# A change to a kernel

A Trainium2 kernel in Tile. Each change is traced through the code before it is run; then its result is given, and at the end why.

## The inputs

From the reference program:

~~~python
D_MODEL = 1024
BATCH = 1
SEQ = 512
DEPTH = 1
DEC_BATCH = 1
DEC_SEQ = 1024
PAST_LEN = 128
GRID_W = 64
HGRN_HEADS = 4
HGRN_DK = 128
HGRN_DV = 128
HGRN_WIDTH = HGRN_HEADS * HGRN_DV
CHUNK = 64
NA_HEADS = 8
NA_DH = 64
NA_WIDTH = NA_HEADS * NA_DH
NA_KH_MAX = 8
NA_KW = 16
NA_QBLK = 16
NA_KBAND = 32
D_FF = 2816
EPS = 1e-6
IN_COLS = 5 * HGRN_WIDTH + 3 * NA_WIDTH
SPLITS = [HGRN_WIDTH, 2 * HGRN_WIDTH, 3 * HGRN_WIDTH, 4 * HGRN_WIDTH, 5 * HGRN_WIDTH,
          5 * HGRN_WIDTH + NA_WIDTH, 5 * HGRN_WIDTH + 2 * NA_WIDTH]
kernel_name = "hymba_hgrn2_natten_encoder"
_drawn_inputs = setup_inputs
def setup_inputs(seed: int = 0) -> dict:
    key = jax.random.key(seed)
    ks = jax.random.split(key, 14)
    n = jax.random.normal
    return {
        "x_prompt": n(ks[0], (BATCH, SEQ, D_MODEL), jnp.float32),
        "x_sample": n(ks[1], (DEC_BATCH, DEC_SEQ, D_MODEL), jnp.float32),
        "norm_mix_w": 1.0 + 0.1 * n(ks[2], (DEPTH, D_MODEL), jnp.float32),
        "w_in": n(ks[3], (DEPTH, D_MODEL, IN_COLS), jnp.float32) * D_MODEL ** -0.5,
        "hgrn_lb": 0.5 * n(ks[4], (DEPTH + 1, 2, HGRN_WIDTH), jnp.float32),
        "hgrn_gnorm_w": 1.0 + 0.1 * n(ks[5], (DEPTH, HGRN_DV), jnp.float32),
        "na_q_norm_w": 1.0 + 0.1 * n(ks[6], (DEPTH, NA_DH), jnp.float32),
        "na_k_norm_w": 1.0 + 0.1 * n(ks[7], (DEPTH, NA_DH), jnp.float32),
        "na_rpb": 0.1 * n(ks[8], (DEPTH, NA_HEADS, 2 * NA_KH_MAX - 1, 2 * NA_KW - 1), jnp.float32),
        "w_out": n(ks[9], (DEPTH, D_MODEL, D_MODEL), jnp.float32) * D_MODEL ** -0.5,
        "norm_ffn_w": 1.0 + 0.1 * n(ks[10], (DEPTH, D_MODEL), jnp.float32),
        "w_gate": n(ks[11], (DEPTH, D_MODEL, D_FF), jnp.float32) * D_MODEL ** -0.5,
        "w_up": n(ks[12], (DEPTH, D_MODEL, D_FF), jnp.float32) * D_MODEL ** -0.5,
        "w_down": n(ks[13], (DEPTH, D_FF, D_MODEL), jnp.float32) * D_FF ** -0.5,
    }
def setup_inputs(seed=0):
    import zlib
    import numpy as np
    out = dict(_drawn_inputs(seed))
    spreads = {}
    factors = {'hgrn_lb': 2.724, 'na_q_norm_w': 4.978, 'na_k_norm_w': 5.375, 'na_rpb': 5.641}
    for name, (base, spread) in spreads.items():
        noise = np.random.default_rng([zlib.crc32(name.encode()), seed]).standard_normal(out[name].shape)
        drawn = base * np.exp(spread * noise) if base else spread * noise
        out[name] = __import__('jax').numpy.asarray(drawn.astype(out[name].dtype))
    for name, factor in factors.items():
        out[name] = (out[name] * factor).astype(out[name].dtype)
    return out
~~~

## The kernel

This version passes the check below. Parts that the changes do not touch are left out, as marked.

~~~python
from contextlib import ExitStack
import concourse.bass as bass
import concourse.tile as tile
from concourse import mybir
from concourse.masks import make_identity
from concourse._compat import with_exitstack
F32 = mybir.dt.float32
F32R = mybir.dt.float32r
I32 = mybir.dt.int32
U8 = mybir.dt.uint8
AF = mybir.ActivationFunctionType
ALU = mybir.AluOpType
AX = mybir.AxisListType
PSUM = bass.MemoryType.PSUM
D = 1024
NK = D // 128
HD = 4
NAH = 8
DFF = 2816
NFF = DFF // 128
EPS = 1e-6
LEVELS = [1, 2, 4, 8, 16, 32, 64]
BANDS = [0, 8, 24, 32]
CTYPE = [0, 1, 1, 2]
NEG = 1e30
NP = NFF // 2
ASIDE = ["A11", "A12", "A22", "S1", "S2", "S3", "S4"]
def cap(ap, off, dims):
    return bass.AP(tensor=ap.tensor, offset=ap.offset + off,
                   ap=[list(ap.ap[0])] + [list(d) for d in dims])
def dap(ap, off, dims):
    return bass.AP(tensor=ap.tensor, offset=ap.offset + off, ap=[list(d) for d in dims])
# ... lines 33 to 45 stand in the diff
        return stack.enter_context(tc.tile_pool(name=name, bufs=1, reuse_waits="tile", **kw))
    cst = new_pool(ctx, "cst")
    main = new_pool(ctx, "main")
    pls = {"main": main}
    pd = new_pool(ctx, "pd", space=PSUM)
    pm = new_pool(ctx, "pm", space=PSUM)
    def dense_ps():
        return pd.tile([128, 512], F32, tag="pd", bufs=4, name="pd")
    def mix_ps():
        return pm.tile([128, 512], F32, tag="pm", bufs=4, name="pm")
    ident = cst.tile([128, 128], F32, name="ident")
    make_identity(nc, ident)
    dram = {}
    for b in "sp":
        for c in range(3, 8):
            dram[b, c] = tc.dram_tile([T[b], 512], F32, name=f"pj_{b}{c}")
        for n in range(8):
# ... lines 63 to 69 stand in the diff
        v, h, a = tmp[:, 0, :n], tmp[:, 1, :n], tmp[:, 2, :n]
        dve.tensor_scalar(out=v, in0=ss, scalar1=scale, scalar2=EPS, op0=ALU.mult, op1=ALU.add)
        dve.tensor_scalar(out=dst.bitcast(I32), in0=v.bitcast(I32), scalar1=-0.5,
                          scalar2=float(0x5F3759DF), op0=ALU.mult, op1=ALU.add)
        dve.tensor_scalar(out=h, in0=v, scalar1=-0.5, scalar2=None, op0=ALU.mult)
        for _ in range(3):
            dve.tensor_tensor(out=a, in0=dst, in1=dst, op=ALU.mult)
            dve.tensor_tensor(out=a, in0=a, in1=h, op=ALU.mult)
            dve.scalar_tensor_tensor(out=dst, in0=a, scalar=1.5, in1=dst, op0=ALU.add,
                                     op1=ALU.mult)
    def act_tiles(name, where="actM"):
        return [pls[where].tile([128, NK, 512], F32R, tag="actT", bufs=2, name=f"{name}{i}")
                for i in range(2)]
    def load_w(src, shape):
        s = main.tile([128, 1024], F32, tag="wst", bufs=2, name="wst")
        w = main.tile([128, 2, 1024], F32R, tag="w", bufs=5, name="w")
        ld.dma_start(out=s.rearrange("p (a b) -> p a b", a=shape[0]), in_=src)
        act.copy(out=w[:, 0, :], in_=s)
        dve.tensor_tensor(out=w[:, 1, :], in0=s, in1=f32(w[:, 0, :]), op=ALU.subtract)
        return w
    def norm_t(load, wrow, pl, tag, bufs, sink, after=None, lag=1):
        x = load()
        yield
        sm = cst.tile([128, 6], F32, tag="nsm", bufs=4, name="nsm")
        v, h, a, y = (sm[:, i:i + 1] for i in range(2, 6))
        xn = [pl.tile([128, 512], F32, tag=tag, bufs=bufs, name="xn") for _ in range(2)]
        for g in range(2):
            act.activation(out=xn[g], in_=x[:, g * 512:g * 512 + 512], func=AF.Square,
                           scale=1.0 / 32, accum_out=sm[:, g:g + 1])
        dve.scalar_tensor_tensor(out=v, in0=sm[:, 0:1], scalar=EPS, in1=sm[:, 1:2], op0=ALU.add,
                                 op1=ALU.add)
        dve.tensor_scalar(out=y.bitcast(I32), in0=v.bitcast(I32), scalar1=-0.5,
                          scalar2=float(0x5F3759DF), op0=ALU.mult, op1=ALU.add)
        dve.tensor_scalar(out=h, in0=v, scalar1=-0.5, scalar2=None, op0=ALU.mult)
        for _ in range(3):
            dve.scalar_tensor_tensor(out=a, in0=y, scalar=h, in1=y, op0=ALU.mult, op1=ALU.mult)
            dve.scalar_tensor_tensor(out=y, in0=a, scalar=1.5, in1=y, op0=ALU.add, op1=ALU.mult)
        for g in range(2):
            gs = slice(g * 512, g * 512 + 512)
            dve.scalar_tensor_tensor(out=xn[g], in0=x[:, gs], scalar=y, in1=wrow[:, gs],
                                     op0=ALU.mult, op1=ALU.mult)
        for _ in range(lag):
            yield
        for g in range(2):
            ps = mix_ps()
            for k in range(4):
                pe.transpose(ps[:, k * 128:k * 128 + 128], xn[g][:, k * 128:k * 128 + 128], ident)
            hi, lo = sink(g)
            pv = ps.rearrange("p (k t) -> p k t", k=4)
            last = act.copy(out=hi, in_=pv)
            if lo is not None:
                dve.tensor_tensor(out=lo, in0=pv, in1=f32(hi), op=ALU.subtract)
        if after is not None:
            after(last)
    def to_tiles(hT, t):
        return lambda g: [hT[i][:, g * 4:g * 4 + 4, t * 128:t * 128 + 128] for i in range(2)]
    def mm_nat(xT, ts, ws, done):
        pss = {}
        for s, slot in enumerate(ws):
            w = slot.rearrange("p h (k c) -> p h k c", k=2)
            for t in ts:
# ... lines 131 to 133 left out
                for j in range(2):
# ... lines 135 to 138 left out
                    pe.matmul(ps, lhsT=xl, rhs=w[:, 0, j, :], start=False, stop=k == NK - 1)
# ... lines 140 to 142 left out
    def mm_tr(ps, xT, w, t0=0, n=512):
        wv = w.rearrange("p h (k c) -> p h k c", k=NK)
        ts = slice(t0, t0 + n)
        for k in range(NK):
            xh, xl = xT[0][:, k, ts], xT[1][:, k, ts]
            pe.matmul(ps[:, ts], lhsT=wv[:, 0, k, :], rhs=xh, start=k == 0, stop=False)
            pe.matmul(ps[:, ts], lhsT=wv[:, 0, k, :], rhs=xl, start=False, stop=False)
            pe.matmul(ps[:, ts], lhsT=wv[:, 1, k, :], rhs=xh, start=False, stop=k == NK - 1)
# ... lines 151 to 153 left out
    active, queue = [], []
    def micro():
        while True:
            while queue and len(active) < mix["window"] and queue[0][0]():
                active.append(queue.pop(0)[1]())
# ... lines 159 to 161 left out
            try:
                next(g)
            except StopIteration:
                continue
            active.append(g)
# ... lines 167 to 173 left out
    norms = {}
    def need(*keys):
        for k in keys:
            for _ in norms[k]:
                pass
    def finish():
        while micro():
            pass
    def set_mix(rate, window):
        def f():
            mix.update(rate=rate, window=window)
        return f
    def always():
        return True
    def w_nat(w, c0):
        return [lambda kk=kk: load_w(
            w[kk * 256:(kk + 1) * 256, c0:c0 + 512].rearrange("(k p) c -> p k c", p=128), (2, 512))
            for kk in range(4)]
    def w_tr(w, c0):
        return [lambda: load_w(w[:, c0:c0 + 128].rearrange("(k p) c -> p k c", p=128), (8, 128))]
# ... lines 194 to 206 stand in the diff
    def hgrn_units(b, h, hTs):
        H = T[b] // 512
        last = 4 * H - 1
        keep = []
        carry = {}
        sc = {}
        def gates(u, ps, i, g):
            pl = pls["hg_" + b]
            if i == 0:
                while hgn["made"] - hgn["used"] >= 2:
                    micro()
# ... lines 218 to 229 stand in the diff
                              scalar2=c1[:, j:j + 1], op0=ALU.mult, op1=ALU.add)
        def half_mix(u, q, F):
            pl = pls["hg_" + b]
            KK = pl.tile([128, 2, 512], F32, tag="KK", bufs=2, name="KK")
            QQ = pl.tile([128, 2, 512], F32, tag="QQ", bufs=3, name="QQ")
            act.activation(out=KK, in_=F, func=AF.Copy, scale=-1.0, bias=1.0)
            dve.tensor_tensor(out=QQ[:, 0, :], in0=F[:, 1, :], in1=q, op=ALU.mult)
            dve.tensor_tensor(out=QQ[:, 1, :], in0=F[:, 0, :], in1=q, op=ALU.mult)
            ks = pl.tile([128, 512], F32, tag="khat", bufs=4, name="ks")
            dve.tensor_tensor(out=ks, in0=KK[:, 0, :], in1=KK[:, 1, :], op=ALU.add)
            def khat(hh):
                kh = pl.tile([128, 512], F32, tag="khat", bufs=4, name="kh")
                act.copy(out=cap(kh, 0, [[2 * hh, 256 // hh], [hh, 2], [1, hh]]),
                         in_=cap(KK, 0, [[2 * hh, 256 // hh], [512 + hh, 2], [1, hh]]))
# ... lines 244 to 255 left out
            def placed(n, src, other):
                for i in range(0, 128, n):
                    j = i ^ n if other else i
                    act.copy(out=A[i:i + n, :, j:j + n],
                             in_=src[i:i + n].rearrange("p (c t) -> p c t", c=4))
            yield
            ps = blocks(32, ks, lambda o: q[:, o:o + 32])
            act.copy(out=A0, in_=ps[:, :128])
            yield
            tot = F
            for li, hh in enumerate(LEVELS):
# ... lines 267 to 273 left out
                kk = cap(KK, 0, [[512 + hh, 2], [2 * hh, nb], [1, hh]])
                dve.tensor_tensor(out=kk, in0=kk, in1=cap(tot, 1, [[n - 1, 2], [2, nb], [0, hh]]),
                                  op=ALU.mult)
# ... lines 277 to 280 left out
                dve.tensor_tensor(out=nt, in0=cap(tot, 0, [[n, 2], [2, nb]]),
                                  in1=cap(tot, 1, [[n, 2], [2, nb]]), op=ALU.mult)
                qb = cap(QQ, 0, [[2 * hh, nb], [1, hh]])
                dve.tensor_tensor(out=qb, in0=qb, in1=cap(tot, n + 1, [[2, nb], [0, hh]]),
                                  op=ALU.mult)
                qf = cap(QQ, 512 + hh, [[2 * hh, nb], [1, hh]])
                dve.tensor_tensor(out=qf, in0=qf, in1=cap(tot, 0, [[2, nb], [0, hh]]),
                                  op=ALU.mult)
# ... lines 289 to 299 left out
                yield
            v = pl.tile([128, 4, 128], F32, tag="v", bufs=3, name="v")
            c0 = h * 128
            ld.dma_start(out=v, in_=dram[b, 3][u * 512:u * 512 + 512, c0:c0 + 128]
# ... lines 304 to 306 left out
            given = [[c for c in range(4) if 4 * u + c != (last, 0)[d]] for d in range(2)]
            span = [slice(g[0] * 128, g[-1] * 128 + 128) for g in given]
            for d in range(2):
# ... lines 310 to 313 left out
                act.copy(out=Kn[:, d, span[d]], in_=ps[:, span[d]])
            yield
            for d in range(2):
# ... lines 317 to 320 left out
                U.append(ps)
            if u < H - 1:
                Ub = pl.tile([128, 512], F32, tag="Ub", bufs=1, name="Ub")
                act.copy(out=Ub[:, span[1]], in_=U[1][:, span[1]])
                U[1] = Ub
            def state(d, g, uc):
# ... lines 327 to 330 left out
                before = carry.get((d, prev))
                if before is None:
                    act.copy(out=out, in_=Un)
                else:
                    dve.scalar_tensor_tensor(out=out, in0=before,
                                             scalar=tot_[:, d, prev % 4:prev % 4 + 1], in1=Un,
                                             op0=ALU.mult, op1=ALU.add)
# ... lines 338 to 340 left out
            for c in range(4):
                g = 4 * u + c + 1
                if g > last:
# ... lines 344 to 363 left out
        def out_half(u):
# ... lines 365 to 386 left out
            sq = pl.tile([128, 512], F32, tag="tmp", bufs=2, name="sq")
            sm = pl.tile([128, 5, 4], F32, tag="hsm", bufs=2, name="sm")
# ... lines 389 to 392 left out
            on = pl.tile([128, 4, 128], F32, tag="on", bufs=1, name="on")
# ... lines 394 to 414 left out
    def na_jobs(b):
        pl = pls["na_" + b]
        H = T[b] // 512
# ... lines 418 to 436 left out
        def squares(p, i):
            for u in range(H):
                sq = pl.tile([128, 512], F32, tag="D", bufs=2, name="sq")
# ... lines 440 to 453 left out
            dd = pl.tile([128, 4, 2, 64], F32, tag="D", bufs=2, name="dd")
# ... lines 455 to 486 left out
        def biases(p, u):
            for hh in range(2):
                bt = bias[u, hh] if H == 2 else \
                    pl.tile([128, 3, nk], F32, tag="bias", bufs=4, name="bias")
                for r in range(8):
                    row = u * 8 + r
# ... lines 493 to 507 left out
        tiles = [(p, u, j) for p in range(4) for u in range(H) for j in range(4)]
        def step(n):
# ... lines 510 to 566 left out
                    S["on"] = pl.tile([128, 512], F32, tag="on", bufs=1, name="on")
# ... lines 568 to 571 left out
            if n < len(tiles):
                p, u, j = tiles[n]
                S["pr", n] = []
                for hh in range(2):
# ... lines 576 to 578 left out
                    dve.tensor_tensor_reduce(out=pr, in0=ps, in1=S["b", p, u, hh][:, CTYPE[j], :],
                                             scale=1.0, scalar=3e38, op0=ALU.add, op1=ALU.min,
                                             accum_out=s3[:, 0:1])
                    act.activation(out=pr, in_=pr, func=AF.Exp, scale=-1.0, bias=s3[:, 0:1],
                                   accum_out=s3[:, 1:2])
# ... lines 584 to 592 left out
            def f():
                for g in fs:
                    g()
# ... lines 596 to 611 left out
        def between(p, k):
            q = p + 1
            if H == 2:
                if k == 0:
                    yield job(scaled, p, 1, 0)
                    if p:
                        yield both(job(biases, p, 1), job(values, p, 2))
                if k == 1:
                    yield both(job(queries, p, 1), *([job(raws, q)] if q < 4 else []))
                    if p:
                        yield job(values, p, 3)
                if q == 4:
                    return
                if k == 2:
                    yield job(squares, q, 1)
                    yield job(squares, q, 0)
                if k == 3:
                    yield both(job(root, q), job(scaled, q, 0, 1))
                if k == 4:
                    yield both(job(keys, q, 0), job(scaled, q, 1, 1))
                    yield job(biases, q, 0)
                if k == 5:
                    yield both(job(keys, q, 1), job(scaled, q, 0, 0))
                if k == 6:
                    yield both(job(queries, q, 0), job(values, q, 0))
                if k == 7:
                    yield job(values, q, 1)
# ... lines 639 to 641 left out
            if k == 0:
                yield both(job(raws, q), job(biases, q, 0))
                yield both(job(squares, q, 1), *[job(values, q, j) for j in range(4)])
            if k == 1:
                yield job(squares, q, 0)
                yield both(job(root, q), job(scaled, q, 0, 1))
            if k == 2:
                yield both(job(keys, q, 0), job(scaled, q, 0, 0))
            if k == 3:
                yield job(queries, q, 0)
        def stream():
            for f in first():
                f()
                yield
            for n in range(len(tiles) + 2):
                step(n)
                yield
                if n < len(tiles):
                    for f in between(n // (4 * H), n % (4 * H)):
                        f()
                        yield
        queue.append((always, stream))
    def drive(units, ahead=2):
        ready = {}
        def load(i):
            if i < len(units) and i not in ready:
                ready[i] = [f() for f in units[i][0]]
        for i, (_, run, before, after) in enumerate(units):
            for a in range(ahead + 1 if i else 1):
                load(i + a)
            if before is not None:
                before()
            run(ready[i])
            if after is not None:
                after()
    c1 = cst.tile([128, 8], F32, name="c1")
    c2 = cst.tile([128, 8], F32, name="c2")
    gw = cst.tile([128, 128], F32, name="gw")
    qkw = cst.tile([128, 128], F32, name="qkw")
    mk = cst.tile([128, 160], U8, name="mk")
    def constants(pl):
        mf = pl.tile([128, 160], F32, name="mf")
        act.dma_start(out=mf, in_=masks)
        dve.tensor_copy(out=mk, in_=mf)
        lb = pl.tile([128, 2, 8], F32, name="lb")
        act.dma_start(out=lb, in_=lbw.rearrange("l d (h p) -> p l (d h)", p=128))
        mx = pl.tile([128, 8], F32, name="mx")
        dve.tensor_tensor(out=mx, in0=lb[:, 0, :], in1=lb[:, 1, :], op=ALU.max)
        for i in range(2):
            dve.tensor_tensor(out=lb[:, i, :], in0=lb[:, i, :], in1=mx, op=ALU.subtract)
        act.activation(out=lb, in_=lb, func=AF.Exp)
        dve.tensor_tensor(out=mx, in0=lb[:, 0, :], in1=lb[:, 1, :], op=ALU.add)
        dve.reciprocal(out=mx, in_=mx)
        dve.tensor_tensor(out=mx, in0=lb[:, 0, :], in1=mx, op=ALU.mult)
        dve.tensor_scalar(out=c1, in0=mx, scalar1=0.5, scalar2=0.5, op0=ALU.mult, op1=ALU.add)
        dve.tensor_scalar(out=c2, in0=mx, scalar1=-0.5, scalar2=0.5, op0=ALU.mult, op1=ALU.add)
        act.dma_start(out=gw, in_=dap(gnw, 0, [[0, 128], [1, 128]]))
        dve.tensor_scalar(out=gw, in0=gw, scalar1=0.25, scalar2=None, op0=ALU.mult)
        act.dma_start(out=qkw[:, 0:64], in_=dap(qnw, 0, [[0, 128], [1, 64]]))
        act.dma_start(out=qkw[:, 64:128], in_=dap(knw, 0, [[0, 128], [1, 64]]))
        dve.tensor_scalar(out=qkw[:, 0:64], in0=qkw[:, 0:64], scalar1=-0.125, scalar2=None,
                          op0=ALU.mult)
        rp = pl.tile([120, 31], F32, name="rp")
        act.dma_start(out=rp, in_=rpb[0].rearrange("h a b -> (h a) b"))
        dve.tensor_scalar(out=rp, in0=rp, scalar1=-1.0, scalar2=None, op0=ALU.mult)
        st.dma_start(out=rpbn_d, in_=rp)
        neg = pl.tile([128, 1440], F32, name="neg")
        pool.memset(neg, NEG)
        act.dma_start(
            out=bias_d.rearrange("t c h r w -> (t c h r w)").rearrange("(p f) -> p f", p=128),
            in_=neg)
        runs = [(0, range(8, 16), 0, 7), (1, range(16), 0, 7), (2, range(9), 8, 7)]
        runs += [(0, [c], 0, 15 - c) for c in range(8)]
        runs += [(2, [c], 16, 15 - c) for c in range(9, 16)]
        for ct, cs, off, dc in runs:
            st.dma_start(
                out=dap(bias_d, (ct * 16 + cs[0]) * 3840 + off,
                        [[32, 120], [3841, len(cs)], [1, 16]]),
                in_=dap(rpbn_d, dc, [[31, 120], [0, len(cs)], [1, 16]]))
    hT = {}
    stack_m = ExitStack()
    pls["actM"] = new_pool(stack_m, "actM")
    actB = ExitStack()
    pls["actB"] = new_pool(actB, "actB")
    stacks = {}
    warm = cst.tile([128, 1], F32, name="warm")
    pool.memset(warm, 0.0)
# ... lines 729 to 774 stand in the diff
        return [w_nat(w_in, 512 * c), in_nat_unit(b, c, hT, groups or by_four(b), between), None,
                None]
    def head_units(b):
        return [[[w_tr(w_in, c * 512 + h * 128)[0] for c in range(3)], hgrn_units(b, h, hT),
                 None, None] for h in range(HD)]
    def open_pool(name, side="right"):
        def f():
            stacks[name] = ExitStack()
            pls[name] = new_pool(stacks[name], name, side=side)
        return f
    def close_pool(name):
        stacks[name].close()
    def chain(*fs):
        def f():
            for g in fs:
# ... lines 790 to 798 stand in the diff
        for u, w in where:
            a = act_tiles(f"o{b}{u}", w)
            for k in range(8):
                s = pls[pl].tile([128, 1024 if tag == "wst" else 512], F32, tag=tag, bufs=bufs,
                                 name="ost")[:, :512]
                st.dma_start(out=s, in_=dram[b, "o", k][:, u * 512:u * 512 + 512])
                act.copy(out=a[0][:, k, :], in_=s)
                dve.tensor_tensor(out=a[1][:, k, :], in0=s, in1=f32(a[0][:, k, :]),
                                  op=ALU.subtract)
            oT[b].append(a)
    def load_x(b):
        xs[b] = []
        for t in range(T[b] // 128):
            x = pls["x1_" + b].tile([128, D], F32, tag="x1", bufs=T[b] // 128, name="x1")
            ld.dma_start(out=x, in_=X[b][t * 128:t * 128 + 128, :])
            xs[b].append(x)
    def out_units(b, where):
        def unit(g):
            def run(ws):
                if g == 0:
                    wrow = pls["xn_" + b].tile([128, D], F32, name="wrow2")
                    act.dma_start(out=wrow, in_=dap(nfw, 0, [[0, 128], [1, D]]))
                    xs[b, "w"] = wrow
                def done(t, ps):
                    x = xs[b][t][:, g * 512:g * 512 + 512]
                    dve.tensor_tensor(out=x, in0=ps, in1=x, op=ALU.add)
                    st.dma_start(out=x1_d[b][t * 128:t * 128 + 128, g * 512:g * 512 + 512], in_=x)
# ... lines 826 to 828 left out
                if g == 1:
                    t0 = T[b] // 128 - 4
                    groups = groups[:-1] + [[t0], [t0 + 1], [t0 + 2], [t0 + 3]]
                for ts in groups:
                    mm_nat(oT[b], ts, ws, done)
            return run
        return [[w_nat(w_out, g * 512), unit(g), None, None] for g in range(2)]
    xs, h2, gate, araw = {}, {}, {}, {}
    def norm2(b, t, where):
        u = t // 4
        if t % 4 == 0:
            if b == "p":
                h2[b, u] = act_tiles(f"h2{b}{u}", where[u])
            else:
                if u == 0:
                    for k in ((1, 1), (0, 0), (1, 0), (0, 1)):
                        araw[k] = pls["araw"].tile([128, 4, 512], F32, name="a%d%d" % k)
                h2[b, u] = [araw[u, g] for g in range(2)]
        sink = to_tiles(h2[b, u], t % 4) if b == "p" else \
            lambda g: (h2[b, u][g][:, :, t % 4 * 128:t % 4 * 128 + 128], None)
        if t >= 2:
            need(("2", b, t - 2))
        g = norm_t(lambda: xs[b][t], xs[b, "w"], pls["xn_" + b], "xn", 4, sink, lag=5)
        next(g)
        next(g)
        norms["2", b, t] = g
        active.insert(0, g)
        if b == "s" and t == 5:
            need(("2", b, 3))
            gate.update(gate_s())
            gate["start"]()
    def gate_units_p():
        us, first, pair = [], [], []
        def gu(f):
            def run(ws):
                fp = pls["ffn_p"]
                pg, pu = dense_ps(), dense_ps()
                if f == 0:
                    for i in range(2):
                        need(*[("2", "p", 2 * i + j) for j in range(2)])
# ... lines 869 to 874 left out
                dve_th = pls["xn_p"].tile([128, 512], F32, tag="xn", bufs=4, name="th")
                act.activation(out=dve_th, in_=pg, func=AF.Tanh, scale=0.5)
                dve.scalar_tensor_tensor(out=gt, in0=dve_th, scalar=1.0, in1=pg, op0=ALU.add,
                                         op1=ALU.mult)
                dve.scalar_tensor_tensor(out=gt, in0=gt, scalar=0.5, in1=pu, op0=ALU.mult,
                                         op1=ALU.mult)
                pair.append(gt)
# ... lines 882 to 887 left out
        for f in range(NFF):
            us.append([w_tr(w_g, f * 128) + w_tr(w_u, f * 128), gu(f), None, None])
        return us
    def store_g(j, c0, n, A, pl):
# ... lines 892 to 894 left out
        pool.tensor_tensor(out=S["S3"], in0=A["A11"], in1=A["A21"], op=ALU.subtract)
        pool.tensor_tensor(out=S["S2"], in0=S["S1"], in1=A["A11"], op=ALU.subtract)
        pool.tensor_tensor(out=S["S4"], in0=A["A12"], in1=S["S2"], op=ALU.subtract)
        for k in ASIDE:
            (act if k in ("A11", "A22") else st).dma_start(out=g_d[k][j][:, c0:c0 + n],
                                                           in_={**A, **S}[k])
    def split(dst, src):
        act.copy(out=dst[0], in_=src)
        dve.tensor_tensor(out=dst[1], in0=src, in1=f32(dst[0]), op=ALU.subtract)
    def three(ps, l, r, start, stop, more=False):
        for i, (a, b_) in enumerate(((0, 0), (0, 1), (1, 0))):
            pe.matmul(ps, lhsT=l[a], rhs=r[b_], start=start and i == 0, stop=stop and i == 2,
                      skip_group_check=more)
    def gate_s():
# ... lines 909 to 921 left out
        def fill(name, src, ts=slice(0, 512), step=1):
# ... lines 923 to 979 left out
        ps = {}
# ... lines 981 to 983 left out
        def start():
            place("A11", "x1_s")
            fill("A11", raw[0, 0])
            ahead(2)
            place("A12", "actR1")
            fill("A12", raw[0, 1])
            ahead(4)
            place("A22", "actR1")
# ... lines 992 to 1005 left out
        def run():
# ... lines 1007 to 1044 left out
            ev = pls["ev1"]
            def tmp(tag, n):
                return ev.tile([128, 512], F32, tag=tag, bufs=n, name=tag)
# ... lines 1048 to 1083 left out
            for j, w, n in order[14:]:
# ... lines 1085 to 1103 left out
                elif n == "P3":
                    taken(w, "A12", p, s[2, w])
                    if w == 1:
                        store_g(j, 0, 512, G, ev)
        return {"start": start, "run": run}
    def down_all():
        pl = pls["ph2"]
        Q = 6
        ret = {n: [pl.tile([128, 512], F32, name=f"{n}_{j}") for j in range(NP)]
# ... lines 1113 to 1115 left out
        def wd(n, j, out):
            r, c = int(n[1]) - 1, int(n[2]) - 1
            ld.dma_start(out=out, in_=w_d[(2 * j + r) * 128:(2 * j + r) * 128 + 128,
                                          c * 512:c * 512 + 512])
        loaded, ready = {}, {}
        def load(n):
            if n >= len(steps):
                return
            i, j = steps[n]
            a = (pl if n % 2 else main).tile([128, 1024], F32, tag="wst", bufs=2,
                                             name="wst")[:, :768]
            ld.dma_start(out=a, in_=g_d[order[i][0]][j])
            bs = {}
            if i == 0:
                wd("B11", j, ret["B11"][j])
            if i == 1:
                wd("B21", j, ret["B21"][j])
                wd("B12", j, ret["B12"][j])
            if i in (2, 6):
                bs["B22"] = pl.tile([128, 512], F32, tag="br", bufs=4, name="br")
                wd("B22", j, bs["B22"])
            loaded[n] = a, bs
        def prep(n):
# ... lines 1139 to 1143 left out
            if i == 1:
                pool.tensor_tensor(out=b11, in0=t3, in1=b11, op=ALU.subtract)
            if i == 2:
                t2 = pl.tile([128, 512], F32, tag="t2", bufs=2, name="t2")
                dve.tensor_tensor(out=t2, in0=bs["B22"], in1=b11, op=ALU.subtract)
                pool.tensor_tensor(out=t3, in0=bs["B22"], in1=t3, op=ALU.subtract)
                pool.tensor_tensor(out=b21, in0=b21, in1=t2, op=ALU.subtract)
            src = [b11, b21, t2 if i == 2 else None, t3, b21, b11, bs.get("B22")][i]
            ao = main.tile([128, 2, 1024], F32R, tag="w", bufs=5, name="ao")
            ao = [ao[:, k, :768] for k in range(2)]
            bo = pls["bo"].tile([128, 2, 512], F32R, tag="bo", bufs=4, name="bo")
            bo = [bo[:, k, :] for k in range(2)]
            split(bo, src)
            split(ao, a)
# ... lines 1158 to 1161 left out
        def x1(q, r, c):
            b, *ts = place[q]
            x = pl.tile([128, 512], F32, tag="x", bufs=4, name="x")
            ld.dma_start(out=x, in_=x1_d[b][ts[r] * 128:ts[r] * 128 + 128, c * 512:c * 512 + 512])
            return x
        def out(q, r, c, ps, add):
            b, *ts = place[q]
            y = pl.tile([128, 512], F32, tag="y", bufs=4, name="y")
            dve.tensor_tensor(out=y, in0=ps, in1=add, op=ALU.add)
            act.dma_start(out=Y[b][ts[r] * 128:ts[r] * 128 + 128, c * 512:c * 512 + 512], in_=y)
# ... lines 1172 to 1176 left out
        def taken(i, q, ps):
            if i == 0:
                act.copy(out=s1[q], in_=ps)
# ... lines 1180 to 1191 left out
        for n in range(4):
            load(n)
# ... lines 1194 to 1196 left out
        for n, (i, j) in enumerate(steps):
            load(n + 4)
# ... lines 1199 to 1205 left out
                      j == 0 and fresh, j == NP - 1, order[i][0] not in ("A11", "S2", "S1"))
                if j == NP - 1:
                    taken(i, q, pss[q])
            if j == 0:
                fresh = False
    def close(name):
        return lambda: close_pool(name)
    def before(us, i, *fs):
        us[i][2] = chain(*(([us[i][2]] if us[i][2] else []) + list(fs)))
        return us
    def after(us, i, *fs):
        us[i][3] = chain(*fs)
        return us
    def weave(a, b_):
        r = []
# ... lines 1221 to 1229 stand in the diff
    h0, h1 = by_four("s")
    us = [in_unit("s", 3), in_unit("s", 4), in_unit("s", 5, [h0])]
    units += before(us, 0, load_hs1, finish, close("hg_p"), open_pool("na_p"),
                    lambda: na_jobs("p"), set_mix(0.7, 1))
    h, n = head_units("s"), {5: in_unit("s", 5, [h1]), 6: in_unit("s", 6)}
    n[7] = in_unit("s", 7, None, lambda: load_oT("p", [(0, "actM")], "actB", "ev", 2))
    us = [h[0], n[5], h[1], h[2], n[6], h[3], n[7]]
    units += before(us, 0, finish, close("na_p"), open_pool("hg_s"), set_mix(0.75, 2))
    us = before(out_units("p", ["actM"]), 0, actB.close, open_pool("x1_p", "left"),
                open_pool("xn_p", "left"), lambda: load_x("p"))
    us += gate_units_p()
    before(us, 0, finish, close("hg_s"), open_pool("na_s"), lambda: na_jobs("s"),
                    set_mix(0.43, 1))
    before(us, 2, open_pool("ffn_p", "left"))
    units += us
    def late():
        finish()
        close_pool("na_s")
        for n in ("tp", "actR1", "actR2"):
            open_pool(n)()
        load_oT("s", [(0, "actR1"), (1, "actR2")], "tp", "wst", 2)
    def later():
        open_pool("araw")()
        open_pool("xn_s")()
    before(us, -4, late)
    us = before(out_units("s", [None, None]), 0, close("ffn_p"), close("xn_p"), close("x1_p"),
                stack_m.close, open_pool("x1_s", "left"), later, lambda: load_x("s"))
    units += us
    def tail(ws):
        need(("2", "s", 5))
        gate["run"]()
        for n in ("ev1", "actR2", "actR1", "tp", "aop", "x1_s"):
            close_pool(n)
        open_pool("bo")()
        open_pool("ph2", "left")()
        down_all()
        close_pool("ph2")
# ... lines 1267 to 1273 stand in the diff
    import numpy as np
    s, t = np.arange(128) % 32, np.arange(32)
    return np.stack([(s[:, None] // (2 * h) == t[None, :] // (2 * h)) &
                     (s[:, None] // h != t[None, :] // h) for h in LEVELS[:-2]], 1)\
        .astype(np.float32).reshape(128, -1)
def build(inputs):
    import numpy as _np
# ... lines 1281 to 1286 stand in the diff
        args.append(nc.dram_tensor(f"in_{name}_dram", a.shape, mybir.dt.from_np(a.dtype),
                                   kind="ExternalInput").ap())
    m = level_masks()
    arrays["level_masks"] = m
    args.append(nc.dram_tensor("level_masks", m.shape, F32, kind="ExternalInput").ap())
    for i, shape in enumerate(_OUTS):
        args.append(nc.dram_tensor(f"out_{i}_dram", shape, F32, kind="ExternalOutput").ap())
    with tile.TileContext(nc) as tc:
        trunk(tc, *args)
    return nc, arrays
def kernel(**inputs):
    from concourse.bass_utils import run_bass_kernel_spmd as _run
    nc, arrays = build(inputs)
    r = _run(nc, [arrays], core_ids=[0])
    return tuple(r.results[0][f"out_{i}_dram"] for i in range(len(_OUTS)))
~~~

## The check

Each version is built for the chip and then run in the instruction-level simulator with its race detector on. The run must end, and the outputs must be finite and agree with the reference within bounds. A version can fail by a data race, a semaphore race, a deadlock, NaN or inf, wrong values, a read of memory that it has not written, or a refusal by the build. The simulator fills memory that was never written with NaN and refuses most reads of bytes that still belong to an earlier tile. Tile gives a tile its slot at its first write; tiles of one tag take their slots in the order in which the code first writes them, while other ready work may be reordered; a deadlock over slots is found when the kernel is built.

## Change 1, to the kernel above

~~~diff
--- before.py
+++ after.py
@@ -33,13 +33,14 @@
 def f32(ap):
     return ap.bitcast(F32)
 @with_exitstack
-def trunk(ctx, tc, x_p, x_s, nmw, w_in, lbw, gnw, qnw, knw, rpb, w_out, nfw, w_g, w_u, w_d,
+def trunk(ctx, tc, x_p, x_s, xt_p, xt_s, nmw, w_in, lbw, gnw, qnw, knw, rpb, w_out, nfw, w_g, w_u, w_d,
           masks, y_p, y_s):
     nc = tc.nc
     pe, dve, act, pool = nc.tensor, nc.vector, nc.scalar, nc.gpsimd
     ld, st = nc.sync, nc.gpsimd
     w_in, w_out, w_g, w_u, w_d = w_in[0], w_out[0], w_g[0], w_u[0], w_d[0]
     X = {"s": x_s[0], "p": x_p[0]}
+    XT = {"s": xt_s, "p": xt_p}
     Y = {"s": y_s[0], "p": y_p[0]}
     T = {"s": 1024, "p": 512}
     def new_pool(stack, name, **kw):
@@ -63,7 +64,7 @@
             dram[b, "o", n] = tc.dram_tile([128, T[b]], F32, name=f"ot_{b}{n}")
     x1_d = {b: tc.dram_tile([T[b], D], F32, name=f"x1_{b}") for b in "sp"}
     g_d = {n: tc.dram_tile([NP, 128, 768], F32, name=f"g_{n}") for n in ASIDE}
-    hs1_d = tc.dram_tile([2, 128, NK, 512], F32, name="hs1_d")
+    rs_d = {b: tc.dram_tile([T[b] // 128, 128], F32, name=f"rs_{b}") for b in "sp"}
     bias_d = tc.dram_tile([3, 16, NAH, 15, 32], F32, name="bias_d")
     rpbn_d = tc.dram_tile([NAH * 15, 31], F32, name="rpbn_d")
     def rsqrt(dst, ss, n, scale, tmp):
@@ -194,13 +195,15 @@
     def in_nat_unit(b, c, hTs, groups, between):
         def done(t, ps):
             ev = pls["actB"].tile([128, 512], F32, tag="ev", bufs=2, name="ev")
-            act.copy(out=ev, in_=ps)
+            if b == "p":
+                act.activation(out=ev, in_=ps, func=AF.Copy, scale=rs_p[:, t:t + 1])
+            else:
+                act.copy(out=ev, in_=ps)
             act.dma_start(out=dram[b, c][t * 128:t * 128 + 128, :], in_=ev)
         def run(ws):
             for ts in groups:
                 if ts[0] == 4 and between is not None:
                     between()
-                need(*[(b, t) for t in ts])
                 mm_nat(hTs[b], ts, ws, done)
         return run
     hgn = {"made": 0, "used": 0}
@@ -218,12 +221,18 @@
                 hgn["made"] += 1
                 thq = pl.tile([128, 512], F32, tag="tmp", bufs=2, name="thq")
                 g["q"] = q = pl.tile([128, 512], F32, tag="q", bufs=2, name="q")
+                if b == "p":
+                    dve.tensor_tensor(out=q, in0=ps, in1=rows["p"], op=ALU.mult)
+                    ps = q
                 act.activation(out=thq, in_=ps, func=AF.Tanh, scale=0.5)
                 dve.scalar_tensor_tensor(out=q, in0=thq, scalar=1.0, in1=ps, op0=ALU.add,
                                          op1=ALU.mult)
                 g["F"] = pl.tile([128, 2, 512], F32, tag="F", bufs=2, name="F")
                 return
             F, d = g["F"], i - 1
+            if b == "p":
+                dve.tensor_tensor(out=F[:, d, :], in0=ps, in1=rows["p"], op=ALU.mult)
+                ps = F[:, d, :]
             act.activation(out=F[:, d, :], in_=ps, func=AF.Tanh, scale=0.5)
             j = d * 4 + h
             dve.tensor_scalar(out=F[:, d, :], in0=F[:, d, :], scalar1=c2[:, j:j + 1],
@@ -729,46 +738,65 @@
     act.activation(out=warm, in_=warm, func=AF.Tanh)
     stacks["n0"] = ExitStack()
     n0 = new_pool(stacks["n0"], "n0", side="right")
-    wrow1 = n0.tile([128, D], F32, name="wrow1")
-    def normed(b, t, sink, after=None, lag=1):
-        def load():
+    nw = cst.tile([128, NK], F32, name="nw")
+    act.dma_start(out=nw, in_=nmw)
+    rs_p = cst.tile([128, 4], F32, name="rs_p")
+    rows = {}
+    def stats(b, ts, rs):
+        n = len(ts)
+        sm = n0.tile([128, 5, n], F32, tag="sm", bufs=2, name="sm")
+        for i, t in enumerate(ts):
             x = n0.tile([128, D], F32, tag="x", bufs=4, name="x")
-            ld.dma_start(out=x, in_=X[b][t * 128:t * 128 + 128, :])
-            return x
-        return norm_t(load, wrow1, n0, "xn", 4, sink, after, lag)
-    def norm_p():
-        hT["p"] = [act_tiles("hp", "actB")]
-        def after(last):
-            with tc.issue_after(last.ins):
-                constants(n0)
-        for t in range(4):
-            g = normed("p", t, to_tiles(hT["p"][0], t), after if t == 3 else None)
-            norms["p", t] = g
-            next(g)
-            if t == 0:
-                act.dma_start(out=wrow1, in_=dap(nmw, 0, [[0, 128], [1, D]]))
-                next(g)
-            else:
-                queue.append((always, lambda g=g: g))
+            st.dma_start(out=x, in_=X[b][t * 128:t * 128 + 128, :])
+            yield
+            sq = n0.tile([128, D], F32, tag="sq", bufs=2, name="sq")
+            act.activation(out=sq, in_=x, func=AF.Square, accum_out=sm[:, 0, i:i + 1])
+        yield
+        rsqrt(rs, sm[:, 0, :], n, 1.0 / D, sm[:, 2:5, :])
+        yield
+    def staged(b, u, kk, pool_, tag, bufs):
+        t = pool_.tile([128, D], F32, tag=tag, bufs=bufs, name="xt")
+        ld.dma_start(out=t.rearrange("p (k t) -> p k t", k=2),
+                     in_=XT[b][kk * 256:kk * 256 + 256, u * 512:u * 512 + 512]
+                     .rearrange("(k p) t -> p k t", p=128))
+        return t.rearrange("p (k t) -> p k t", k=2)
+    def norm_p(kk):
+        if kk == 0:
+            hT["p"] = [act_tiles("hp", "actB")]
+        x = staged("p", 0, kk, n0, "xt", 4)
+        for k in (2 * kk, 2 * kk + 1):
+            hi, lo = (h[:, k, :] for h in hT["p"][0])
+            act.activation(out=hi, in_=x[:, k % 2, :], func=AF.Copy, scale=nw[:, k:k + 1])
+            dve.scalar_tensor_tensor(out=lo, in0=x[:, k % 2, :], scalar=nw[:, k:k + 1],
+                                     in1=f32(hi), op0=ALU.mult, op1=ALU.subtract)
+    def norm_rest():
+        for _ in stats("p", range(4), rs_p):
+            pass
+        st.dma_start(out=rs_d["p"].rearrange("t p -> p t"), in_=rs_p)
+        rows["p"] = pls["actB"].tile([128, 512], F32, name="rows_p")
+        st.dma_start(out=rows["p"], in_=dap(rs_d["p"], 0, [[0, 128], [1, 512]]))
+        constants(n0)
+    def normed(u, pool_, row, xpool, tag, bufs):
+        hT["s"][u] = act_tiles(f"hs{u}", pool_)
+        for kk in range(4):
+            x = staged("s", u, kk, xpool, tag, bufs)
+            yield
+            for k in (2 * kk, 2 * kk + 1):
+                h = x[:, k % 2, :]
+                dve.scalar_tensor_tensor(out=h, in0=h, scalar=nw[:, k:k + 1], in1=row,
+                                         op0=ALU.mult, op1=ALU.mult)
+                split([y[:, k, :] for y in hT["s"][u]], h)
+                yield
     def norm_s():
-        hT["s"] = [act_tiles("hs0"), None]
-        def half1(t):
-            hh = []
-            def sink(g):
-                if g == 0:
-                    hh[:] = [n0.tile([128, NK, 128], F32R, tag=f"hp{i}", bufs=2, name=f"hp{i}")
-                             for i in range(2)]
-                return [y[:, g * 4:g * 4 + 4, :] for y in hh]
-            def after(last):
-                for i in range(2):
-                    st.dma_start(out=hs1_d[i][:, :, t * 128 - 512:t * 128 - 384], in_=f32(hh[i]))
-            return normed("s", t, sink, after, 1)
-        for t in range(8):
-            def start(t=t):
-                norms["s", t] = g = half1(t) if t >= 4 else \
-                    normed("s", t, to_tiles(hT["s"][0], t), lag=1)
-                return g
-            queue.append((always, start))
+        hT["s"] = [None, None]
+        def work():
+            rs = n0.tile([128, 8], F32, name="rs_s")
+            yield from stats("s", range(8), rs)
+            st.dma_start(out=rs_d["s"].rearrange("t p -> p t"), in_=rs)
+            row = n0.tile([128, 512], F32, name="row")
+            ld.dma_start(out=row, in_=dap(rs_d["s"], 0, [[0, 128], [1, 512]]))
+            yield from normed(0, "actM", row, n0, "xt", 4)
+        queue.append((always, work))
     def by_four(b):
         return [range(i, i + 4) for i in range(0, T[b] // 128, 4)]
     def in_unit(b, c, groups=None, between=None):
@@ -790,9 +818,10 @@
                 g()
         return f
     def load_hs1():
-        hT["s"][1] = act_tiles("hs1", "actB")
-        for i in range(2):
-            ld.dma_start(out=f32(hT["s"][1][i]), in_=hs1_d[i])
+        row = pls["actB"].tile([128, 512], F32, tag="ev", bufs=2, name="row")
+        ld.dma_start(out=row, in_=dap(rs_d["s"], 512, [[0, 128], [1, 512]]))
+        for _ in normed(1, "actB", row, main, "wst", 2):
+            pass
     oT = {}
     def load_oT(b, where, pl, tag, bufs):
         oT.setdefault(b, [])
@@ -1221,9 +1250,14 @@
         for x, y in zip(a, b_):
             r += [x, y]
         return r + a[len(b_):] + b_[len(a):]
-    units = [in_unit("p", 3, [[0], [1], [2, 3]]), in_unit("p", 4)]
-    norm_p()
-    before(units, 0, norm_s, set_mix(1.8, 2))
+    def with_x(kk, f):
+        def g():
+            norm_p(kk)
+            return f()
+        return g
+    units = [in_unit("p", 3), in_unit("p", 4)]
+    units[0][0] = [with_x(kk, f) for kk, f in enumerate(units[0][0])]
+    before(units, 0, norm_rest, norm_s, set_mix(1.8, 2))
     h, n = head_units("p"), {c: in_unit("p", c) for c in (5, 6, 7)}
     us = [h[0], h[1], n[5], h[2], h[3], n[6], n[7]]
     units += before(us, 0, finish, close("n0"), open_pool("hg_p"), set_mix(0.75, 2))
@@ -1267,7 +1301,7 @@
         close_pool("bo")
     units.append([[], tail, None, None])
     drive(units)
-_INS = ['x_prompt', 'x_sample', 'norm_mix_w', 'w_in', 'hgrn_lb', 'hgrn_gnorm_w', 'na_q_norm_w',
+_INS = ['x_prompt', 'x_sample', 'xt_prompt', 'xt_sample', 'norm_mix_w', 'w_in', 'hgrn_lb', 'hgrn_gnorm_w', 'na_q_norm_w',
         'na_k_norm_w', 'na_rpb', 'w_out', 'norm_ffn_w', 'w_gate', 'w_up', 'w_down']
 _OUTS = [(1, 512, 1024), (1, 1024, 1024)]
 def level_masks():
@@ -1281,6 +1315,10 @@
     import concourse.bacc as _bacc
     nc = _bacc.Bacc("TRN2", target_bir_lowering=False, num_devices=1)
     arrays, args = {}, []
+    inputs = dict(inputs)
+    for b in ("prompt", "sample"):
+        inputs["xt_" + b] = _np.asarray(inputs["x_" + b])[0].T
+    inputs["norm_mix_w"] = _np.asarray(inputs["norm_mix_w"])[0].reshape(NK, 128).T
     for name in _INS:
         a = _np.ascontiguousarray(inputs[name])
         arrays[f"in_{name}_dram"] = a
~~~

### Trace

1. Hunks in order.
- Signature, `XT`: two new DRAM inputs, x transposed, [1024,512] and [1024,1024].
- `hs1_d` becomes `rs_d[b]`, shape [T/128,128].
- `done`: for p, the copy out of PSUM is scaled by `rs_p[:, t:t+1]`. `need` is removed.
- `gates`: for p, PSUM is multiplied by `rows["p"]` into `q` or `F[:, d, :]` before Tanh.
- Norm block: `nw`, `rs_p` (cst); `stats`, `staged`, `norm_p(kk)`, `norm_rest`, `normed`, `norm_s`; n0 tags `sm`, `x`, `sq`, `xt`; `rows_p` in actB.
- `load_hs1`: `row` on tag `ev` (bufs 2), x staged on main's `wst` (bufs 2).
- Unit 0's loaders call `norm_p(kk)`; `norm_rest` runs before unit 0.
- `build`: host transposes; `nmw` becomes [128,8].

2. Indices. `reshape(NK, 128).T` gives `nw[p,k] = w[k*128+p]`. `staged` puts feature `kk*256+k*128+p` at `x[p,k,:]`. For kk=0, chunks 0 and 1; for kk=3, rows 768:1024, chunks 6 and 7, with `k % 2` picking 0 and 1. That equals the old layout `hT[:, k, token]` left by the transposes. For s with u=1 the columns are 512:1024 of a 1024-wide tensor, in range.

3. Statistics. `Square` without scale sums x² over 1024 into `sm[:, 0, i]`. `rsqrt` uses `scale` 1/1024 plus EPS, equal to the old (x/32)² sum. `sm[:, 2:5, :]` is [128,3,n], and `tmp[:, 0..2, :n]` gives v, h, a, each written before it is read. `dst` is written by the integer seed first. All of `sm[:, 0, :]` is filled: i=0..3 for p, 0..7 for s. Tag `sm` has two tiles and two slots. Tags `x` (4) and `sq` (2) are released by the Square alone.

4. The `rs_d` round trip. `rs_d["p"].rearrange("t p -> p t")` sends `rs_p[p,t]` to element `t*128+p`, the token index. The last dim steps 128 elements. The Trainium skill, DMA: Bandwidth & Descriptors, says such a dim lowers to one descriptor per element: 512 for p, 1024 for s, 32 and 64 per engine over 16 engines. It lists this as slow, not as refused; whether the builder accepts it is not visible in the printed lines. The read `dap(rs_d["p"], 0, [[0,128],[1,512]])` repeats the source only, which that page allows. `load_hs1` reads offset 512, elements 512..1023, all written by the [128,8] store. The same page warns that one queue does not order two DMAs; here both accesses name the tile's tensor (`ap.tensor`), so Tile adds the wait, as for `dap(rpbn_d, ...)` after its store.

5. Deferred scaling for p. hT["p"] holds x·w only. In `mm_nat` the partitions are tokens of tile t, so `rs_p[:, t]` for t=0..3 is the right per-partition scale. In `gates` tokens lie along the 512 columns, and `rows["p"]` holds the scale per column; p has H=1, so u=0 only. For i=0: `q = ps*rows`, `thq = tanh(q/2)`, `q = (thq+1)*q` in place, elementwise on identical ranges. The tensor_tensor has one PSUM input and one SBUF input, legal on VectorE. Columns 0..2 go through `gates` and 3..7 through `done`, so every consumer of hT["p"] is scaled. x·w is of order 1, so nothing overflows.

6. Who writes before the first read? `drive` at i=0 runs `load(0)`, which runs `norm_p(0..3)`, filling all 8 chunks of hi and lo. Then `before()` runs `norm_rest`, writing `rs_p` and `rows["p"]`, then `run`. `nw` is loaded at definition, earlier still. `constants(n0)` is traced in `norm_rest`, before any gate. The removed `need` forced the norm generators to the end. For p the writes are now synchronous. For s half 0, `work` is drained by `finish` before the head units of p, ahead of `close("n0")` and long before `in_unit("s", 3)`. Half 1 is written in `load_hs1`, the first step of that unit's `before`. `hT["s"]` has both entries when `by_four("s")` runs.

7. Operands. `act.activation(out=hi, func=Copy, scale=nw[:, k:k+1])` writes F32R from ScalarE with an fp32 pointer scale; the Trainium skill, ScalarE: Activation LUTs, gives scale as an immediate or a [128,1] pointer. `lo = x*nw - f32(hi)` starts both SBUF inputs and the scalar at partition 0. hi+lo reproduces the fp32 product. `split` receives a list of two [128,512] views, matching `dst[0]`, `dst[1]`.

8. Slots in `load_hs1`. Does `row` on `ev` block a later `done`? Earlier `ev` tiles belong to p's units and end with their DMA out. `row` takes one slot until its last read in `normed`; the next `done` takes the other. That last read needs hs1's slots in actB: tag `actT`, 2 slots, held by hp0 and hp1 until the matmuls of unit p7. Those need p7's weights, traced earlier. `drive` prefetches s3 and s4 weights before `load_hs1`; their `wst` tiles wait on `w` slots (5). s3's four weights take slots as p7's four free, leaving one for s4's first; s4's second then needs a slot freed by s3's matmuls.

9. That chain needs a closer count. `load(i+a)` for a=0..2 at i=s3 traces s3, s4 and s5 weights, twelve `wst` tiles, before the four `xt` tiles on the same tag `wst`. Tiles of one tag are first written in code order. `w` tiles in order: s3 w0..w3, s4 w0 take the five slots. s4 w1 and s4 w2 land in the two `wst` slots and wait for a `w` slot. A `w` slot frees when s3 w0 is released.

10. When is s3 w0 released? `run` loops `for ts in groups: mm_nat(hTs[b], ts, ws, done)` over `by_four("s")`: range(0,4), then range(4,8). Both use all of `ws`, so w0's last reader is a matmul of group 4..7, whose lhsT is hT["s"][1]. That is written by `split` from `x`, staged on `wst`, behind s4 w1, w2, w3 and s5's four. Cycle: `xt` waits for a `wst` slot, held by s4 w1's staging tile, which waits for a `w` slot, held by s3 w0, which waits for the group 4..7 matmul, which waits for `xt`. Even with s3 w0 freed by k=0,1 alone, that needs `xt` kk=0. The old `load_hs1` wrote hs1 by DMA from `hs1_d` without touching `wst`, so no such edge existed. The selection of hT["s"][1] for t≥4 is in left-out lines 131 to 138, but no other tile holds tokens 512..1023.

11. Remaining. n0 grows: `x` 16 KiB, `sq` 8, `xt` 16, `row` 2, against `wrow1` 4, `x` 16, `xn` 8, `hp` 16 before; it shrinks by about 2 KiB, and actB gains 2 KiB. The total at later phases cannot be formed. `load_oT` on `wst` uses pool `tp`, separate.

12. Weighing. The slot cycle of step 10 holds on every schedule, given code-order first writes on `wst` and `w`, and is found at build. A refusal of the strided `rs_d` store or of the extra 2 KiB would come earlier but is only possible. The forecast is a deadlock over slots.

Verdict before the run: it deadlocks (chance of passing: 6 in 100).

### Result

The version deadlocked.

~~~text
DeadlockException: Deadlock detected!
Tile w_2290 (needed by I-2292, InstTensorCopy from kernel.py::88) is waiting for a slot of tag 'w' (without tag= or offset=, a tile's tag is its name) of pool 'main' (bufs=5); all of that tag's slots are held by w_1924, w_1929, w_1934, w_1939, w_2285.
Tile wst_2299 (needed by I-2301, InstDMACopy from kernel.py::87) is waiting for a slot of tag 'wst' (without tag= or offset=, a tile's tag is its name) of pool 'main' (bufs=2); all of that tag's slots are held by wst_2289, wst_2294.
If the tiles on a line above must be live at the same time, raise bufs= for their tag or give some of them another tag.
  line 1337, in kernel: nc, arrays = build(inputs)
  line 1332, in build: with tile.TileContext(nc) as tc:
~~~

## Trying a fix

Step 10 found it: w_2290 is s4's second weight behind s3's w_1924 to w_1939 and s4's w_2285; wst_2289 and wst_2294 wait with it, wst_2299 is the next weight, and the `xt` tiles queue behind. Staging off `wst` is needed; `ev` adds no bytes.

~~~diff
--- before.py
+++ after.py
@@ -821,6 +821,11 @@
         row = pls["actB"].tile([128, 512], F32, tag="ev", bufs=2, name="row")
         ld.dma_start(out=row, in_=dap(rs_d["s"], 512, [[0, 128], [1, 512]]))
-        for _ in normed(1, "actB", row, main, "wst", 2):
-            pass
+        hT["s"][1] = act_tiles("hs1", "actB")
+        for k in range(NK):
+            h = pls["actB"].tile([128, 512], F32, tag="ev", bufs=2, name="xt")
+            ld.dma_start(out=h, in_=XT["s"][k * 128:k * 128 + 128, 512:1024])
+            dve.scalar_tensor_tensor(out=h, in0=h, scalar=nw[:, k:k + 1], in1=row,
+                                     op0=ALU.mult, op1=ALU.mult)
+            split([y[:, k, :] for y in hT["s"][1]], h)
     oT = {}
     def load_oT(b, where, pl, tag, bufs):
~~~

`row` holds one `ev` slot and eight [128,512] chunks pass through the other. Each waits only for its `split`, which needs the `actT` slots freed by p's matmuls, whose weights come earlier. No `wst` edge remains, and `ev` keeps its 2 KiB size. The build had reached the scheduler, so tracing passed. A later slot cycle, a space refusal or wrong values hidden by the deadlock remain possible but look less likely than a pass. Chance of passing: 82 in 100.

The patched version passed the check.

The run confirms that no slot cycle remains and that the outputs agree, though the patched version was not run on a chip. The patch cures the fault and keeps the change; chunks now load one at a time. "Each waits only for its `split`" is false: a chunk waits for the slot's previous user, and its product for `row`. "Is needed" is untested.

## Why change 1 failed

The deciding rule is Tile's: tiles of one tag are first written in code order, so a tile that a unit's work needs must not queue behind weights prefetched for later units when those hold all of that tag's slots and wait for slots that only that work frees.

The kernel before the change has the same prefetch. It was protected there because hs1 was filled by DMA straight from `hs1_d`, with no staging tile.

On a chip. The build stops while the instructions are being ordered, so no program exists and nothing reaches a chip.

The trace in hindsight. Three details are false, and none changes the verdict. Step 9 says `load(i+a)` at i=s3 traces the weights of s3, s4 and s5. Only s5's are traced there, because `load` skips units already in `ready`, and s3's and s4's were traced two units and one unit earlier; all twelve still precede `xt`. Step 6 says `hT["s"]` has both entries when `by_four("s")` runs, but that call runs while the unit list is built, before `drive`; the entries are there when s3's `run` starts. Step 11 opens with "n0 grows", while its own sums, 42 KiB against 44, show that it shrinks.

Steps 9 and 10 decided it. Step 10's reading of `hT["s"][1]` for t ≥ 4 rested on left-out lines, as it said; the deadlock fits that reading. The strided `rs_d` store of step 4 stays in the patched version, so the build accepts it. `rows_p` stays in actB, so the extra 2 KiB of step 11 fits. The order on `ev` that step 8 weighed was not run on its own, because the patch puts eight chunks between `row` and the next `done`.

To carry over. When a change stages new data on a tag that a prefetching loader also uses, list that tag's tiles in code order, prefetched ones included. Then check that no tile ahead of the new one waits on a slot that only work fed by the new tile can free.
